# A change to a kernel

A Trainium2 kernel in raw Bass. Each change is traced through the code before it is run; then its result is given, and at the end why.

## The inputs

From the reference program:

~~~python
D_MODEL = 1024
BATCH = 1
SEQ = 512
DEPTH = 2
HEAD_DIM = 64
GROUP_HEADS = 4
GROUP_WIDTH = GROUP_HEADS * HEAD_DIM
N_GROUPS = 4
MIX_WIDTH = N_GROUPS * GROUP_WIDTH
BLOCK = 128
NEG_INF = -1e30
FOX_H = GROUP_HEADS
FOX_BIAS_INIT = 3.0
MLA_H = GROUP_HEADS
MLA_Q_RANK = D_MODEL // 4
MLA_KV_RANK = D_MODEL // 8
MLA_NOPE = HEAD_DIM
MLA_ROPE = HEAD_DIM // 2
MLA_V = HEAD_DIM
ROPE_THETA = 10000.0
SB_H = GROUP_HEADS
SWA_H = GROUP_HEADS
SWA_KV_H = 2
WINDOW = 128
D_FF = ((8 * D_MODEL + 767) // 768) * 256
ALPHA = (2.0 * DEPTH) ** 0.25
BETA = (8.0 * DEPTH) ** -0.25
SPLIT_SIZES = (
    FOX_H * HEAD_DIM, FOX_H * HEAD_DIM, FOX_H * HEAD_DIM, FOX_H,
    MLA_Q_RANK, MLA_KV_RANK, MLA_ROPE,
    SB_H * HEAD_DIM, SB_H * HEAD_DIM, SB_H * HEAD_DIM,
    SWA_H * HEAD_DIM, SWA_KV_H * HEAD_DIM, SWA_KV_H * HEAD_DIM,
)
IN_WIDTH = sum(SPLIT_SIZES)
MIX_WIDTH_2 = D_MODEL
DA_WIDTH = MIX_WIDTH_2 // 2
SC_WIDTH = MIX_WIDTH_2 // 4
DA_HEAD_DIM = 64
Q_BLOCK = 128
def setup_inputs(seed=0):
    out = dict(first_inputs(seed))
    for name, value in second_inputs(seed + 1).items():
        if name != "x":
            out[name + "_2"] = value
    return out
def setup_inputs(seed=0):
    import zlib
    import numpy as np
    out = dict(_drawn_inputs(seed))
    spreads = {}
    factors = {'fox_b_f': 26.392,
     'mla_g_q': 8.0,
     'mla_g_kv': 4.183,
     'swa_sinks': 3.68,
     'mix_g': 2.832,
     'ffn1_norm_2': 4.28,
     'lam_k1_2': 5.857,
     'lam_k2_2': 8.0,
     'subln_gain_2': 20.45,
     'lru_conv_b_2': 13.626,
     'lru_ba_2': 170.939,
     'lru_bx_2': 64.0,
     'ffn2_norm_2': 6.345,
     'final_norm_2': 21.102,
     'mix_norm_2': 3.077,
     'lru_wa_2': 3.109}
    for name, (base, spread) in spreads.items():
        noise = np.random.default_rng([zlib.crc32(name.encode()), seed]).standard_normal(out[name].shape)
        drawn = base * np.exp(spread * noise) if base else spread * noise
        out[name] = __import__('jax').numpy.asarray(drawn.astype(out[name].dtype))
    for name, factor in factors.items():
        out[name] = (out[name] * factor).astype(out[name].dtype)
    return out
~~~

## The kernel

This version passes the check below. Parts that the changes do not touch are left out, as marked.

~~~python
from contextlib import ExitStack, contextmanager
import math
import numpy as np
import concourse.bass as bass
from concourse import mybir
F32 = mybir.dt.float32
F32R = mybir.dt.float32r
ALU = mybir.AluOpType
ACT = mybir.ActivationFunctionType
AX = mybir.AxisListType
P = 128
D = 1024
S = 512
DEPTH = 2
HD = 64
DC = D // P
TT = S // P
FF = 2816
FC = FF // P
# ... lines 20 to 23 left out
SLOTS = 4
# ... lines 25 to 31 left out
C1 = dict(mix_g=0, ln1_g=8, ln1_b=16, ln2_g=24, ln2_b=32, g_q=40, g_kv=42, b_f=43, sink=44)
N1 = 48
C2 = dict(ffn1=0, mix=8, ffn2=16, sc_w=24, lru_w=30, lru_b=38, ba=40, bx=42, lam=44, subln=46,
# ... lines 35 to 37 left out
LAYERS = ("layer1", "layer2")
GROUPS = ("fox", "mla", "stick", "swa")
# ... lines 40 to 45 stand in the diff
    return [(c, None) for c in range(first)] + [(c, s) for s in range(2) for c in range(first, DC)]
def ln_key(tag, c, s, *name):
    return (*(name or LN_SOURCE[tag]), c) + (() if c < LN_HALVED[tag] else (s,))
# ... lines 49 to 53 left out
GROUP_ITEMS = 2 * TT
# ... lines 55 to 69 left out
    for key, begin, end in DIFF_FILLERS:
# ... lines 71 to 75 left out
    return next((key for key, _, end in DIFF_FILLERS if end == n), None)
# ... lines 77 to 88 left out
    for key, begin, end in FILLERS:
# ... lines 90 to 94 left out
    return next((key for key, _, end in FILLERS if end == n), None)
def group_at(n, behind):
    g, at = divmod(n - GROUP_ITEMS - behind, GROUP_ITEMS)
# ... lines 98 to 117 left out
    def within(self, layer, l):
        kept, self.lap = self.lap, (layer, l)
        yield
        self.lap = kept
    @contextmanager
    def loop(self, engine, name, rounds):
        with engine.Fori(0, rounds) as i:
            self.loops.append((name, rounds, i))
            for s in self.signals:
                s.enter()
            yield i
            for s in self.signals:
                s.leave(name, rounds)
            self.loops.pop()
class Signal:
    def __init__(self, counts, sem, name, credit=0):
        self.counts, self.sem, self.name, self.credit = counts, sem, name, credit
# ... lines 135 to 142 left out
        for key in mine:
# ... lines 144 to 146 left out
        self.counts.found[self.name] = self.events
# ... lines 148 to 151 left out
        if self.here(key) in known:
            return self.here(key)
        return key if key in known else next(k for k in ((layer, DEPTH - 1, key) for layer in LAYERS) if k in known)
    def done(self, key, n=1):
        key = self.here(key)
        assert key not in self.events, (self.name, key)
        self.total += n
        self.events[key] = [self.total, {}]
        self.open[-1].append(key)
        self.counts.found[self.name] = self.events
        return self.sem, n
    def number(self, key, rounds=None):
# ... lines 164 to 166 left out
        value, loops = self.counts.known[self.name][found]
# ... lines 168 to 171 left out
    def after(self, key, rounds=None):
        return self.sem, self.number(key, rounds)
    def before(self, key):
        return self.sem, self.number(key) - self.credit
    def carried(self, first, again):
        if not self.counts.known:
            return self.sem, 1
        layer, l = self.counts.lap
        return self.sem, self.count((layer, l - 1, again)) if l else self.number(first)
# ... lines 181 to 183 left out
        value, loops = self.counts.known[self.name][self.find(key)]
        assert all(each % depth == 0 for each, _ in loops.values()), (self.name, key, loops)
        return (value - self.credit - 1) % depth
def build(nc, t, known):
    counts = Counts(known)
    loop = counts.loop
    with ExitStack() as ctx:
# ... lines 191 to 195 left out
        counts.signals = []
# ... lines 197 to 200 left out
        resid = sb("resid", [P, DC, S])
# ... lines 202 to 204 left out
        ident = sb("ident", [P, P])
# ... lines 206 to 208 left out
        ones = sb("ones", [P, P])
        zero = sb("zero", [P, 2])
        par1 = sb("par1", [P, N1])
        par2 = sb("par2", [P, N2 + 2])
        small = sb("small", [P, 128])
# ... lines 214 to 217 left out
        ln_shift, ln_sum, ln_squares, ln_square = overlay(
            ("ln_shift", [P, S], F32), ("ln_sum", [P, S], F32), ("ln_squares", [P, S], F32),
            ("ln_square", [P, 2, S], F32))
        tails, = overlay(("tails", [P, 4, S], F32))
        _, t5_lo = overlay(("factor_kept", [P, S], F32), ("t5_lo", [P, 8, 256], F32R))
        sb("place_of_factors", [P, 5 * S])
        work = sb("work", [P, 4, S])
        xn_hi, xn_lo = overlay(("xn_hi", [P, DC, S], F32R), ("xn_lo", [P, DC, S], F32R))
# ... lines 226 to 234 left out
        _, probs, probs_t = overlay(("kept_through_attention", [P, 30, S], F32), ("probs", [P, 8, S], F32),
                                    ("probs_t", [P, 2, turned_at(TT), P], F32))
# ... lines 237 to 242 left out
        _, da_k, mix_hi_late, da_v, _, sc_c, factor_squared, lru_x, lru_g, xr, gate_r, _, _, mix_lo_heads = overlay(
# ... lines 244 to 256 left out
        sb("place_of_h", [P, 2 * FC * S])
        bank_a = [ctx.enter_context(nc.psum_tensor(f"bank_a{i}", [P, S], F32)) for i in range(2)]
        bank_v = [ctx.enter_context(nc.psum_tensor(f"bank_v{i}", [P, S], F32)) for i in range(2)]
        bank_s = [ctx.enter_context(nc.psum_tensor(f"bank_s{i}", [P, S], F32)) for i in range(4)]
        stat_bank = bank_s[3]
        out_in_scores = bank_s[2]
        def mix_row_bank(g):
            return bank_s[0] if g == 2 else bank_s[3]
        t5_dram = t["t5_rows"]
        def as_r(ap):
# ... lines 267 to 272 left out
        par2_in = signal("par2_in")
# ... lines 274 to 279 left out
        w_used = signal("w_used", SLOTS)
        sums = signal("sums")
        scores_ready = signal("scores_ready")
        turned = signal("turned")
        a_read = signal("a_read", 2)
        s_read = signal("s_read", 4)
        x_hi = signal("x_hi")
        squared = signal("squared")
        rooted = signal("rooted")
        affine = signal("affine")
        gated = signal("gated")
        act_step = signal("act_step")
        v_read = signal("v_read", 2)
        end_read = signal("end_read")
        x_lo = signal("x_lo")
        value = signal("value")
        centered = signal("centered")
        scaled = signal("scaled")
        diag_ready = signal("diag_ready")
        row_max = signal("row_max")
        probs_ready = signal("probs_ready")
        added = signal("added")
        product = signal("product")
        dve_step = signal("dve_step")
# ... lines 304 to 339 left out
        def _(pe):
            def a_bank(key):
                pe.wait_ge(*a_read.before(key))
                return bank_a[a_read.slot(key, 2)]
            def v_bank(key):
                pe.wait_ge(*v_read.before(key))
                return bank_v[v_read.slot(key, 2)]
# ... lines 347 to 358 left out
            def project(key, bank, wait=None, hi=xn_hi, lo=xn_lo):
                u = unit(key)
                b = bank(key)
                for c in range(DC):
                    if wait:
                        pe.wait_ge(*wait(c))
                    mm = mm3(b[:, :], *w_tile(u, c), hi[:, c, :], lo[:, c, :], c == 0, c == DC - 1)
                mm.then_inc(*w_used.done(key))
# ... lines 367 to 382 left out
            def token_sums(key, source, n=0, bank=stat_bank):
                for tile in range(TT):
                    mm = pe.matmul(bank[:, n + tile:n + tile + 1], source[:, tile * P:(tile + 1) * P],
                                   ones[:, 0:1], start=True, stop=True, skip_group_check=True)
                mm.then_inc(*sums.done(key))
            def spread(tag, groups=1, diagonal=diag):
                for g in range(groups):
# ... lines 390 to 398 stand in the diff
            def ln_shift_sum(tag):
                pe.wait_ge(*added.after((tag, "first")))
# ... lines 401 to 417 stand in the diff
                    u = w_used.slot(("wo", c), SLOTS)
                    for k in ks:
                        if c == 0:
                            pe.wait_ge(*x_lo.after(("mixnorm", k)))
# ... lines 422 to 445 left out
                for s, cut in enumerate(HALVES):
# ... lines 447 to 457 stand in the diff
                        for p, pair in enumerate(pairs):
                            c = n - p * lag
# ... lines 460 to 463 left out
                            for key, bank in pair:
                                if key not in units:
                                    units[key], banks[key] = unit(key), bank(key)
                                mm = mm3(banks[key][:, cut], *w_tile(units[key], c), xn_hi[:, c, cut], xn_lo[:, c, cut],
# ... lines 468 to 476 stand in the diff
                        key = (tag, "down", c, s) if len(halves) > 1 else (tag, "down", c)
                        b = v_bank(key)
                        for f in range(FC):
                            i = c * FC + f
# ... lines 481 to 501 stand in the diff
            def ffn(tag, split, stats):
                for k in range(2):
# ... lines 504 to 506 left out
                    project((tag, "up0", k), v_bank)
                    if k == 0:
# ... lines 509 to 514 stand in the diff
                for j in range(n):
                    mm = pe.transpose(b[:, j * P:(j + 1) * P], source[:, j * P:(j + 1) * P], ident[:, :])
# ... lines 517 to 745 left out
            for n in range(6):
# ... lines 747 to 749 left out
                    pe.matmul(out, rel_hi[rows, m, :], bucket_r[rows, cut], start=True, stop=False)
                    mm = pe.matmul(out, rel_lo[rows, m, :], bucket_r[rows, cut], start=False, stop=True)
# ... lines 752 to 758 stand in the diff
                token_sums(("lat", "sum", 0), mla_q[:, 0, :])
                pe.wait_ge(*squared.after(("lat", 2)))
# ... lines 761 to 789 left out
                    mm.then_inc(*(sums.done(("uv", n)) if n < 2 else w_used.done("ukv")))
# ... lines 791 to 802 stand in the diff
                spread("rms2")
                pe.wait_ge(*dve_step.after("lam_products"))
                pe.matmul(stat_bank[:, 8:10], ones[0:HD, :], small[0:HD, 64:66], start=True, stop=True,
                          skip_group_check=True).then_inc(*sums.done("lam_sums"))
# ... lines 807 to 835 left out
        def _(act):
            def a_bank(key):
                return bank_a[a_read.slot(key, 2)]
# ... lines 839 to 842 left out
            def square(key, source, out):
                act.activation(out, source, ACT.Square).then_inc(*squared.done(key))
# ... lines 845 to 851 left out
            def apply_norm(tag, groups, per, dest):
                for c in range(groups * per):
                    last = c % per == per - 1
# ... lines 855 to 863 left out
            def gained(tag, column, ready):
                for c in range(DC):
                    ready(c)
                    act.activation(xn_hi[:, c, :], resid[:, c, :], ACT.Copy, scale=par2[:, column + c:column + c + 1]
                                   ).then_inc(*x_hi.done((tag, c)))
# ... lines 869 to 875 stand in the diff
                    if c > 1:
# ... lines 877 to 903 stand in the diff
                    act.wait_ge(*w_used.after((tag, gate, k)))
                    act.activation(work[:, k, :], a_bank((tag, gate, k))[:, :], ACT.Silu
                                   ).then_inc(*a_read.done((tag, gate, k)))
                    act.wait_ge(*v_read.after((tag, up, k)))
                    act.activation(h_hi[:, at, :], work[:, 2 + k:3 + k, :], ACT.Copy
                                   ).then_inc(*x_hi.done((tag, h, k)))
                for k in range(2):
                    hidden(k, slice(k, k + 1), "gate0", "up0", "h0")
# ... lines 912 to 932 stand in the diff
                act.activation(slot[:, 0:n], b[:, 0:n], ACT.Exp, bias=small[:, 32 + item:33 + item],
# ... lines 934 to 1029 left out
            for l in counts.laps("layer1"):
# ... lines 1031 to 1075 left out
                keep_sums("swa", 3)
                mix_root(3, 1)
# ... lines 1078 to 1089 stand in the diff
                t5 = da_v[:, :, :].rearrange("p t c -> p (t c)").rearrange("p (m k) -> p m k", k=256)
                act.dma_start(t5, t["t5_skewed"]).then_inc(*par_in.done("tables2", 16))
# ... lines 1092 to 1170 left out
        def _(dve):
            def v_bank(key):
                return bank_v[v_read.slot(key, 2)]
            def step(ins, key):
                ins.then_inc(*dve_step.done(key))
                dve.wait_ge(*dve_step.after(key))
# ... lines 1177 to 1180 left out
            def split_lo_half(tag, c, s):
                dve.wait_ge(*x_hi.after((tag, c, s)))
                dve.tensor_tensor(xn_lo[:, c, HALVES[s]], resid[:, c, HALVES[s]], xn_hi[:, c, HALVES[s]].bitcast(F32),
                                  ALU.subtract).then_inc(*x_lo.done((tag, c, s)))
# ... lines 1185 to 1229 left out
            def gained_lo(tag, column, c):
                dve.wait_ge(*x_hi.after((tag, c)))
                dve.scalar_tensor_tensor(out=xn_lo[:, c, :], in0=resid[:, c, :], scalar=par2[:, column + c:column + c + 1],
                                         in1=xn_hi[:, c, :].bitcast(F32), op0=ALU.mult, op1=ALU.subtract
                                         ).then_inc(*x_lo.done((tag, c)))
                sum_squares(tag, c)
            def times_factor(out, signalled, ready, source=None):
                dve.wait_ge(*ready)
# ... lines 1238 to 1245 stand in the diff
                    dve.scalar_tensor_tensor(out=resid[:, c, :], in0=resid[:, c, :], scalar=ALPHA, in1=ln_shift[:, :],
                                             op0=ALU.mult, op1=ALU.add).then_inc(*dve_step.done((tag, "base", c)))
                def evict(c, s):
                    cut = ln_cut(s)
                    dve.wait_ge(*ready(c, s))
                    dve.wait_ge(*dve_step.after((tag, "base", c)))
                    dve.tensor_tensor(resid[:, c, cut], resid[:, c, cut], out_bank(c, s)[:, cut], ALU.add
                                      ).then_inc(*v_read.done(ln_key(tag, c, s)))
                def add_sum(c, s):
                    cut = ln_cut(s)
                    dve.wait_ge(*v_read.after(ln_key(tag, c, s)))
                    if c > 3:
                        dve.wait_ge(*added.after(ln_key(tag, c - 1, s, tag, "sum")))
                    dve.tensor_tensor(ln_sum[:, cut], (resid[:, 2, :] if c == 3 else ln_sum[:, :])[:, cut],
                                      resid[:, c, cut], ALU.add).then_inc(*added.done(ln_key(tag, c, s, tag, "sum")))
                def add_square(c, s):
                    cut = ln_cut(s)
                    dve.wait_ge(*squared.after(ln_key(tag, c, s, tag)))
                    if c > 1:
                        dve.wait_ge(*added.after(ln_key(tag, c - 1, s, tag, "squares")))
                    dve.tensor_tensor(ln_squares[:, cut], (ln_square[:, 0, :] if c == 1 else ln_squares[:, :])[:, cut],
# ... lines 1267 to 1298 stand in the diff
                                             op0=ALU.mult, op1=ALU.add).then_inc(*v_read.done(ln_key(tag, c, None)))
                dve.wait_ge(*v_read.after(ln_key(tag, 1, None)))
                dve.tensor_tensor(work[:, 3, :], resid[:, 0, :], resid[:, 1, :], ALU.add).then_inc(*added.done((tag, "first")))
# ... lines 1302 to 1304 left out
                evict(2, None)
# ... lines 1306 to 1331 stand in the diff
                    dve.wait_ge(*w_used.after((tag, up, k)))
                    dve.tensor_tensor(work[:, 2 + k, :], work[:, k, :], v_bank((tag, up, k))[:, :], ALU.mult
                                      ).then_inc(*v_read.done((tag, up, k)))
                    hidden_lo(tag, k, at, h)
                for k in range(2):
                    hidden(k, slice(k, k + 1), "gate0", "up0", "h0")
                with loop(dve, tag, FC // 2 - 1) as i:
                    for k in range(2):
                        hidden(k, bass.ds(i * 2 + (2 + k), 1), "gate", "up", "h")
            def hidden_lo(tag, k, at, h):
# ... lines 1342 to 1363 stand in the diff
            def down(tag, after_chunk):
                for c in range(DC):
                    key = (tag, "down", c)
                    dve.wait_ge(*down_ready(tag, c))
                    dve.scalar_tensor_tensor(out=resid[:, c, :], in0=v_bank(key)[:, :], scalar=0.5,
                                             in1=resid[:, c, :], op0=ALU.mult, op1=ALU.add).then_inc(*v_read.done(key))
                    after_chunk(c)
            def keep(key, ready, out, rows=slice(0, P), n=S):
                dve.wait_ge(*ready.after(key))
                dve.tensor_copy(out, v_bank(key)[rows, 0:n]).then_inc(*v_read.done(key))
# ... lines 1374 to 1510 left out
            for l in counts.laps("layer1"):
# ... lines 1512 to 1570 left out
                for h in range(4):
                    r = slice(h * ROPE, (h + 1) * ROPE)
                    ins = dve.tensor_tensor(work[64:96, h, :], b[r, :], rope[r, 1, :], ALU.mult)
# ... lines 1574 to 1580 left out
                mix_diagonals(3, 1)
                mix_apply(3)
# ... lines 1583 to 1594 stand in the diff
                                            par2[0:HD, C2[k]:C2[k] + 1], ALU.mult)
                ins.then_inc(*dve_step.done("lam_products"))
# ... lines 1597 to 1792 left out
    pairs = [0, 2, 1, 3]
# ... lines 1794 to 1796 left out
        cut = dict(zip("fq fk fv fg cq ckv kr sq sk sv wq wk wv".split(), np.split(
            w, np.cumsum([256, 256, 256, 4, 256, 128, 32, 256, 256, 256, 256, 128]), axis=1)))
        first = np.zeros((D, P), np.float32)
# ... lines 1800 to 1833 left out
    pairs = [0, 2, 1, 3]
    par1 = np.zeros((DEPTH, P, N1), np.float32)
    par2 = np.zeros((DEPTH + 1, P, N2 + 2), np.float32)
# ... lines 1837 to 1850 left out
        for name, source in (("ffn1", "ffn1_norm_2"), ("mix", "mix_norm_2"), ("ffn2", "ffn2_norm_2"),
                             ("lru_b", "lru_conv_b_2"), ("lam", "lru_lambda_2"), ("subln", "subln_gain_2")):
# ... lines 1853 to 1867 left out
    par2[DEPTH] = par2[DEPTH - 1]
    return par1, par2, lru_w
def _tables():
    at = np.arange(P)
# ... lines 1872 to 1878 left out
    scale = f32(96.0 ** -0.5)
# ... lines 1880 to 1890 left out
    return dict(ident=np.eye(P, dtype=f32), mask=causal, strict=strict,
                bucket_of=bucket_of, rope=np.ascontiguousarray(rope), alibi=np.ascontiguousarray(alibi))
def arrays(inputs):
    a = {k: np.asarray(v) for k, v in inputs.items()}
    par1, par2, lru_w = _parameters(a)
# ... lines 1896 to 1898 left out
def program(nc, ins):
    t = {name: nc.dram_tensor(f"in_{name}", a.shape, F32, kind="ExternalInput").ap() for name, a in ins.items()}
    t["out"] = nc.dram_tensor("out_0", (P, DC, S), F32, kind="ExternalOutput").ap()
    rows = nc.dram_tensor("t5_rows", (8, P, T5W), F32, kind="Internal")
# ... lines 1903 to 1908 left out
    ins = arrays(inputs)
# ... lines 1910 to 1918 left out
~~~

## The check

Each version is built for the chip and then run in the instruction-level simulator with its race detector on. The run must end, and the outputs must be finite and agree with the reference within bounds. A version can fail by a data race, a semaphore race, a deadlock, NaN or inf, wrong values, a read of memory that it has not written, or a refusal by the build. The simulator fills memory that was never written with NaN and refuses most reads of bytes that still belong to an earlier tile.

## Change 1, to the kernel above

~~~diff
--- before.py
+++ after.py
@@ -40,6 +40,7 @@
 T5W = 3 * P
 HALVES = (slice(0, S // 2), slice(S // 2, S))
 LN_HALVED = dict(ln1=DC - 2, ln2=DC - 1)
+LN_LAG = 3
 LN_SOURCE = dict(ln1=("wo",), ln2=("ffn", "down"))
 def ln_parts(tag):
     first = LN_HALVED[tag]
@@ -390,9 +391,9 @@
                     pe.wait_ge(*diag_ready.after((tag, g)))
                     pe.matmul(bank_s[g][:, :], ones[:, :], diagonal[:, g * TT:(g + 1) * TT, :], start=True, stop=True
                               ).then_inc(*sums.done((tag, "spread", g)))
-            def square_sums(tag, wait=None):
+            def square_sums(tag, wait=None, source=work[:, 2, :]):
                 pe.wait_ge(*(wait or added.after((tag, DC - 1))))
-                token_sums((tag, "sum"), work[:, 2, :])
+                token_sums((tag, "sum"), source)
             def early_sums(tag, ready, source):
                 pe.wait_ge(*ready)
                 token_sums((tag, "sum"), source, 0, a_bank(tag))
@@ -401,17 +402,25 @@
                 pe.matmul(bank_s[0][:, :], ones[:, :], work[:, 3, :], start=True, stop=True
                           ).then_inc(*sums.done((tag, "shift")))
             def ln_stats(tag, s):
-                cut = HALVES[s]
-                b = bank_s[1 + s]
-                pe.wait_ge(*added.after(ln_key(tag, DC - 2, s, tag, "sum")))
-                pe.matmul(b[:, HALVES[0]], ones[:, :], ln_sum[:, cut], start=True, stop=False)
-                pe.wait_ge(*v_read.after(ln_key(tag, DC - 1, s)))
-                pe.matmul(b[:, HALVES[0]], ones[:, :], resid[:, DC - 1, cut], start=False, stop=True)
-                pe.wait_ge(*added.after(ln_key(tag, DC - 2, s, tag, "squares")))
-                pe.matmul(b[:, HALVES[1]], ones[:, :], ln_squares[:, cut], start=True, stop=False)
-                pe.wait_ge(*squared.after(ln_key(tag, DC - 1, s, tag)))
-                pe.matmul(b[:, HALVES[1]], ones[:, :], ln_square[:, (DC - 1) % 2, cut], start=False, stop=True
-                          ).then_inc(*sums.done((tag, "stats", s)))
+                pairs = (((ln_sum[:, :], added.after(ln_key(tag, DC - 2, s, tag, "sum"))),
+                          (resid[:, DC - 1, :], v_read.after(ln_key(tag, DC - 1, s)))),
+                         ((ln_squares[:, :], added.after(ln_key(tag, DC - 2, s, tag, "squares"))),
+                          (ln_square[:, (DC - 1) % 2, :], squared.after(ln_key(tag, DC - 1, s, tag)))))
+                for n, pair in enumerate(pairs):
+                    for _, ready in pair:
+                        pe.wait_ge(*ready)
+                    for t in range(2):
+                        column = bank_s[0][:, 4 * s + 2 * n + t:4 * s + 2 * n + t + 1]
+                        tile = slice((2 * s + t) * P, (2 * s + t + 1) * P)
+                        for k, (source, _) in enumerate(pair):
+                            mm = pe.matmul(column, source[:, tile], ones[:, 0:1], start=k == 0, stop=k == 1,
+                                           skip_group_check=True)
+                mm.then_inc(*sums.done((tag, "stats", s)))
+            def ln_spread(tag, s):
+                for n, name in enumerate(("rstd", "offset")):
+                    pe.wait_ge(*diag_ready.after((tag, name, s)))
+                    pe.matmul(bank_s[1 + s][:, HALVES[n]], ones[:, :], work[:, 2 + s, HALVES[n]], start=True, stop=True,
+                              skip_group_check=True).then_inc(*sums.done((tag, name, s)))
             def project_out(tag):
                 banks = [v_bank(("wo", 0)), None, out_in_scores]
                 def chunks(c, ks):
@@ -447,11 +456,11 @@
                     for c, u in zip((DC - 2, DC - 1), used):
                         b = v_bank(("wo", c, s))
                         for k in range(DC):
+                            if s == 1 and k == 5:
+                                (ln_stats if c == DC - 2 else ln_spread)(tag, 0)
                             mm = mm3(b[:, cut], *w_tile(u, k), xn_hi[:, k, cut], xn_lo[:, k, cut], k == 0, k == DC - 1)
                         mm.then_inc(*(w_used.done(("wo", c)) if s else sums.done(("wo", c, s))))
-                        if s == 1 and c == DC - 2:
-                            ln_stats(tag, 0)
-            def project_halves(pairs, wait, lag, between=None):
+            def project_halves(pairs, wait, lag, stats=None, spread_factors=None):
                 units, banks = {}, {}
                 for s, cut in enumerate(HALVES):
                     for n in range(DC + lag):
@@ -468,9 +477,11 @@
                                          c == 0, c == DC - 1)
                                 if s == 1 and c == DC - 1:
                                     mm.then_inc(*w_used.done(key))
-                        if between and s == 0 and n == lag:
-                            between()
-            def down(tag, norm=None):
+                        if stats and s == 0 and n == 1:
+                            stats()
+                        if spread_factors and s == 0 and n == DC:
+                            spread_factors()
+            def down(tag, norm=None, done=1):
                 for c in range(DC):
                     halves = HALVES if norm and c == DC - 1 else (slice(0, S),)
                     for s, cut in enumerate(halves):
@@ -481,21 +492,23 @@
                             if i % 8 == 0 and s == 0:
                                 unit((tag, "wd", i // 8))
                             u = w_used.slot((tag, "wd", i // 8), SLOTS)
-                            if c == 0:
-                                pe.wait_ge(*(x_lo.after((tag, "h", f % 2), f // 2 - 1) if f > 1 else x_lo.after((tag, "h0", f))))
+                            if c == 0 and f < 2 * done:
+                                pe.wait_ge(*x_lo.after((tag, f"h{f // 2}", f % 2)))
+                            elif c == 0:
+                                pe.wait_ge(*x_lo.after((tag, "h", f % 2), f // 2 - done))
                             mm = mm3(b[:, cut], *w_tile(u, i % 8), h_hi[:, f, cut], h_lo[:, f, cut], f == 0, f == FC - 1)
                             if i % 8 == 7 and s == len(halves) - 1:
                                 mm.then_inc(*w_used.done((tag, "wd", i // 8)))
                             elif f == FC - 1:
                                 mm.then_inc(*sums.done(key))
-                            if s == 1 and f == 8:
+                            if s == 1 and f == 5:
                                 ln_stats(norm, 0)
+                            if s == 1 and f == 17:
+                                ln_spread(norm, 0)
                     if norm and c == 2:
                         ln_shift_sum(norm)
-                if norm:
-                    ln_stats(norm, 1)
-            def ffn_rest(tag):
-                with loop(pe, tag, FC // 2 - 1):
+            def ffn_rest(tag, done=1):
+                with loop(pe, tag, FC // 2 - done):
                     for k in range(2):
                         project((tag, "gate", k), a_bank)
                         project((tag, "up", k), v_bank)
@@ -509,6 +522,25 @@
                         spread(stats[0])
                 ffn_rest(tag)
                 down(tag)
+            def ffn_halves(tag):
+                project_halves([[((tag, "gate0", k), a_bank), ((tag, "up0", k), v_bank)] for k in range(2)],
+                               lambda c, s: x_lo.after(("ln2", c, s)), LN_LAG, *late_half("ln2", "layer1", DEPTH - 1))
+                project((tag, "gate1", 0), a_bank)
+                square_sums("rms1", added.after(("first", DC - 1)), ln_sum[:, :])
+                project((tag, "up1", 0), v_bank)
+                spread("rms1")
+                project((tag, "gate1", 1), a_bank)
+                project((tag, "up1", 1), v_bank)
+                ffn_rest(tag, 2)
+                down(tag, None, 2)
+            def late_half(tag, layer, l):
+                def stats():
+                    with counts.within(layer, l):
+                        ln_stats(tag, 1)
+                def spread_factors():
+                    with counts.within(layer, l):
+                        ln_spread(tag, 1)
+                return stats, spread_factors
             def turn(key, source, n):
                 pe.wait_ge(*probs_ready.after(key))
                 b = a_bank(key)
@@ -752,7 +784,8 @@
                 mm.then_inc(*sums.done(("t5", n)))
             for l in counts.laps("layer1"):
                 project_halves(((("kr", v_bank), (("c", 0), a_bank)), ((("c", 1), a_bank), (("fk", 0), v_bank))),
-                               lambda c, s: x_lo.carried(("in1", c, s), ("ln2", c, s)), 4)
+                               lambda c, s: x_lo.carried(("in1", c, s), ("ln2", c, s)), LN_LAG,
+                               *(late_half("ln2", "layer1", l - 1) if l else ()))
                 project(("c", 2), a_bank)
                 project(("fq", 0), a_bank)
                 pe.wait_ge(*added.after(("lat", "pair")))
@@ -791,12 +824,15 @@
                 attention()
                 project_out("ln1")
                 project_halves([[(("ffn", "gate0", k), a_bank), (("ffn", "up0", k), v_bank)] for k in range(2)],
-                               lambda c, s: x_lo.after(("ln1", c, s)), 4, lambda: ln_stats("ln1", 1))
+                               lambda c, s: x_lo.after(("ln1", c, s)), LN_LAG, *late_half("ln1", "layer1", l))
                 ffn_rest("ffn")
                 down("ffn", "ln2")
             for l in counts.laps("layer2"):
-                ffn("ffn1", lambda c: x_lo.carried(("first", c), ("next", c)),
-                    ("rms1", added.carried(("first", DC - 1), ("next", DC - 1))))
+                if l == 0:
+                    ffn_halves("ffn1")
+                else:
+                    ffn("ffn1", lambda c: x_lo.carried(("next", c), ("next", c)),
+                        ("rms1", added.carried(("next", DC - 1), ("next", DC - 1))))
                 project(("lg", 0), a_bank, is_split("rms2"))
                 square_sums("rms2")
                 project(("lg", 1), a_bank)
@@ -869,7 +905,7 @@
                     if c >= 2:
                         act.wait_ge(*added.after((tag, max(c - 2, 1))))
                     square((tag, c), resid[:, c, :], work[:, c % 2, :])
-            def norm_ln(tag, columns):
+            def norm_ln(tag, columns, last=False):
                 g, b = (C1[x] for x in columns)
                 def square_of(c, s):
                     act.wait_ge(*(centered.after((tag, c)) if c < 2 else v_read.after(ln_key(tag, c, s))))
@@ -877,27 +913,32 @@
                         act.wait_ge(*added.after(ln_key(tag, max(c - 2, 1), s, tag, "squares")))
                     square(ln_key(tag, c, s, tag), resid[:, c, ln_cut(s)], ln_square[:, c % 2, ln_cut(s)])
                 def factors(s):
-                    mean, var = work[:, 2, HALVES[s]], work[:, 3, HALVES[s]]
-                    act.wait_ge(*dve_step.after((tag, "mean", s)))
-                    act.activation(var, mean, ACT.Square).then_inc(*act_step.done((tag, "mean2", s)))
                     act.wait_ge(*dve_step.after((tag, "var", s)))
-                    act.activation(var, var, ACT.Sqrt).then_inc(*rooted.done((tag, s)))
-                def apply(s):
+                    act.activation(small[:, 16 * s + 8:16 * s + 10], small[:, 16 * s + 6:16 * s + 8], ACT.Sqrt
+                                   ).then_inc(*rooted.done((tag, s)))
+                def apply(s, at):
                     cut = HALVES[s]
-                    factors(s)
                     for c in range(DC):
                         gain, bias = par1[:, g + c:g + c + 1], par1[:, b + c:b + c + 1]
+                        hi_gain, hi_bias = (small[:, 64 + c:65 + c], small[:, 72 + c:73 + c]) if last else (gain, bias)
                         act.wait_ge(*scaled.after((tag, c, s)))
-                        act.activation(xn_hi[:, c, cut], resid[:, c, cut], ACT.Identity, scale=gain, bias=bias
+                        act.activation(xn_hi[:, c, cut], resid[:, c, cut], ACT.Identity, scale=hi_gain, bias=hi_bias
                                        ).then_inc(*x_hi.done((tag, c, s)))
                         act.activation(resid[:, c, cut], resid[:, c, cut], ACT.Identity, scale=gain, bias=bias
                                        ).then_inc(*affine.done((tag, c, s)))
-                        if s == 0 and c == 1:
-                            square_of(DC - 1, 1)
-                for c, s in ln_parts(tag)[:-1]:
+                        if c in at:
+                            at[c]()
+                act.activation(small[:, 30:31], ones[:, 0:1], ACT.Sqrt).then_inc(*act_step.done((tag, "root_table")))
+                early = ln_parts(tag).index((DC - 1, 0)) + 1
+                for c, s in ln_parts(tag)[:early]:
                     square_of(c, s)
-                apply(0)
-                apply(1)
+                factors(0)
+                for c, s in ln_parts(tag)[early:-1]:
+                    square_of(c, s)
+                if last:
+                    act.wait_ge(*dve_step.after((tag, "gained")))
+                apply(0, {1: lambda: square_of(DC - 1, 1), 4: lambda: factors(1)})
+                apply(1, {})
                 act.wait_ge(*affine.after((tag, DC - 1, 1)))
             def ffn(tag):
                 def hidden(k, at, gate, up, h):
@@ -912,21 +953,27 @@
                 with loop(act, tag, FC // 2 - 1) as i:
                     for k in range(2):
                         hidden(k, bass.ds(i * 2 + (2 + k), 1), "gate", "up", "h")
-            def ffn_scaled(tag, stats):
+            def ffn_scaled(tag, stats, done=1):
+                def leave_bank(key):
+                    act.wait_ge(*w_used.after(key))
+                    act.activation(work[:, key[2], :], a_bank(key)[:, :], ACT.Copy).then_inc(*a_read.done(key))
+                for k in range(2 * (done - 1)):
+                    leave_bank((tag, "gate0", k))
                 root(stats, 1)
                 def hidden(k, at, gate, up, h):
                     key = (tag, gate, k)
-                    act.wait_ge(*w_used.after(key))
-                    act.activation(work[:, k, :], a_bank(key)[:, :], ACT.Copy).then_inc(*a_read.done(key))
+                    if done == 1 or gate != "gate0":
+                        leave_bank(key)
                     act.wait_ge(*value.after(key))
                     act.activation(work[:, k, :], work[:, k, :], ACT.Silu).then_inc(*gated.done(key))
                     act.wait_ge(*product.after((tag, h, k)))
                     act.activation(h_hi[:, at, :], work[:, 2 + k:3 + k, :], ACT.Copy).then_inc(*x_hi.done((tag, h, k)))
-                for k in range(2):
-                    hidden(k, slice(k, k + 1), "gate0", "up0", "h0")
-                with loop(act, tag, FC // 2 - 1) as i:
+                for n in range(done):
                     for k in range(2):
-                        hidden(k, bass.ds(i * 2 + (2 + k), 1), "gate", "up", "h")
+                        hidden(k, slice(2 * n + k, 2 * n + k + 1), f"gate{n}", f"up{n}", f"h{n}")
+                with loop(act, tag, FC // 2 - done) as i:
+                    for k in range(2):
+                        hidden(k, bass.ds(i * 2 + (2 * done + k), 1), "gate", "up", "h")
             def exp_item(key, slot, n, item):
                 act.wait_ge(*row_max.after(key))
                 b = bank_s[s_read.slot(key, 4)]
@@ -1078,12 +1125,15 @@
                 mix_hi_of(3)
                 norm_ln("ln1", ("ln1_g", "ln1_b"))
                 ffn("ffn")
-                norm_ln("ln2", ("ln2_g", "ln2_b"))
-            act.wait_ge(*par2_in.after("first"))
-            act.wait_ge(*x_lo.after(("ln2", DC - 1, 1)))
-            gained("first", C2["ffn1"], lambda c: None)
+                norm_ln("ln2", ("ln2_g", "ln2_b"), l == DEPTH - 1)
+            act.wait_ge(*sums.after(("ln2", "stats", 1)))
+            for c in range(DC):
+                act.wait_ge(*affine.after(("ln2", c, 1)))
+                if c >= 2:
+                    act.wait_ge(*added.after(("first", max(c - 2, 1))))
+                square(("first", c), resid[:, c, :], ln_square[:, c % 2, :])
             for l in counts.laps("layer2"):
-                ffn_scaled("ffn1", "rms1")
+                ffn_scaled("ffn1", "rms1", 1 if l else 2)
                 gained("rms2", C2["mix"], lambda c: act.wait_ge(*v_read.after(("ffn1", "down", c))))
                 root("rms2", 1)
                 act.dma_start(lru_w[:, :, :], t["lru_w"][l]).then_inc(*lru_in.done("lru_w", 16))
@@ -1238,8 +1288,7 @@
                 dve.tensor_tensor(out, out if source is None else source, scale_by[:, :], ALU.mult).then_inc(*signalled)
             def col(par, table, name, c=0):
                 return par[:, table[name] + c:table[name] + c + 1]
-            def norm_ln(tag, ready):
-                rstd, offset, mean, var = (work[:, n, :] for n in range(4))
+            def norm_ln(tag, ready, last=False):
                 def out_bank(c, s):
                     return out_in_scores if (tag, c) == ("ln1", 2) else v_bank(ln_key(tag, c, s))
                 def base(c):
@@ -1267,32 +1316,53 @@
                                       ln_square[:, c % 2, cut], ALU.add
                                       ).then_inc(*added.done(ln_key(tag, c, s, tag, "squares")))
                 def factors(s):
+                    mean, square, less, var, root, rstd, offset = (small[:, 16 * s + n:16 * s + n + 2]
+                                                                   for n in (0, 2, 4, 6, 8, 10, 12))
+                    dve.wait_ge(*sums.after((tag, "stats", s)))
+                    step(dve.tensor_scalar(mean, bank_s[0][:, 4 * s:4 * s + 2], 1.0 / D, None, ALU.mult), (tag, "mean", s))
+                    dve.tensor_scalar(square, bank_s[0][:, 4 * s + 2:4 * s + 4], 1.0 / D, 1e-5, ALU.mult, ALU.add
+                                      ).then_inc(*dve_step.done((tag, "square", s)))
+                    step(dve.scalar_tensor_tensor(out=less, in0=mean, scalar=-1.0, in1=mean, op0=ALU.mult, op1=ALU.mult),
+                         (tag, "less", s))
+                    dve.tensor_tensor(var, square, less, ALU.add).then_inc(*dve_step.done((tag, "var", s)))
+                    dve.wait_ge(*rooted.after((tag, s)))
+                    step(dve.reciprocal(rstd, root), (tag, "rstd", s))
+                    dve.scalar_tensor_tensor(out=offset, in0=mean, scalar=-1.0, in1=rstd, op0=ALU.mult, op1=ALU.mult
+                                             ).then_inc(*dve_step.done((tag, "offset", s)))
+                    for n, (name, factor_of) in enumerate((("rstd", rstd), ("offset", offset))):
+                        dve.wait_ge(*dve_step.after((tag, name, s)))
+                        for t in range(2):
+                            at = slice((2 * n + t) * P, (2 * n + t + 1) * P)
+                            ins = dve.tensor_scalar(work[:, 2 + s, at], ident[:, :], factor_of[:, t:t + 1], None, ALU.mult)
+                        ins.then_inc(*diag_ready.done((tag, name, s)))
+                def split_lo_gained(c, s):
+                    dve.wait_ge(*x_hi.after((tag, c, s)))
+                    dve.scalar_tensor_tensor(out=xn_lo[:, c, HALVES[s]], in0=resid[:, c, HALVES[s]],
+                                             scalar=col(par2, C2, "ffn1", c), in1=xn_hi[:, c, HALVES[s]].bitcast(F32),
+                                             op0=ALU.mult, op1=ALU.subtract).then_inc(*x_lo.done((tag, c, s)))
+                def apply(s, at):
                     cut, b = HALVES[s], bank_s[1 + s]
-                    dve.wait_ge(*sums.after((tag, "stats", s)))
-                    step(dve.tensor_scalar(mean[:, cut], b[:, HALVES[0]], 1.0 / D, None, ALU.mult), (tag, "mean", s))
-                    step(dve.tensor_scalar(rstd[:, cut], b[:, HALVES[1]], 1.0 / D, 1e-5, ALU.mult, ALU.add),
-                         (tag, "square", s))
-                    dve.wait_ge(*act_step.after((tag, "mean2", s)))
-                    dve.tensor_tensor(var[:, cut], rstd[:, cut], var[:, cut], ALU.subtract).then_inc(*dve_step.done((tag, "var", s)))
-                    dve.wait_ge(*rooted.after((tag, s)))
-                    step(dve.reciprocal(rstd[:, cut], var[:, cut]), (tag, "rstd", s))
-                    step(dve.scalar_tensor_tensor(out=offset[:, cut], in0=mean[:, cut], scalar=-1.0, in1=rstd[:, cut],
-                                                  op0=ALU.mult, op1=ALU.mult), (tag, "offset", s))
-                def apply(s, after_two=None):
-                    cut = HALVES[s]
+                    dve.wait_ge(*sums.after((tag, "rstd", s)))
                     for n in range(DC + 3):
                         if n < DC:
-                            dve.tensor_tensor(resid[:, n, cut], resid[:, n, cut], rstd[:, cut], ALU.mult
+                            dve.tensor_tensor(resid[:, n, cut], resid[:, n, cut], b[:, HALVES[0]], ALU.mult
                                               ).then_inc(*dve_step.done((tag, "times", n, s)))
                         if 1 <= n <= DC:
+                            if n == 1:
+                                dve.wait_ge(*sums.after((tag, "offset", s)))
                             dve.wait_ge(*dve_step.after((tag, "times", n - 1, s)))
-                            dve.tensor_tensor(resid[:, n - 1, cut], resid[:, n - 1, cut], offset[:, cut], ALU.add
+                            dve.tensor_tensor(resid[:, n - 1, cut], resid[:, n - 1, cut], b[:, HALVES[1]], ALU.add
                                               ).then_inc(*scaled.done((tag, n - 1, s)))
                         if n >= 3:
                             dve.wait_ge(*affine.after((tag, n - 3, s)))
-                            split_lo_half(tag, n - 3, s)
-                        if n == 1 and after_two:
-                            after_two()
+                            (split_lo_gained if last else lambda c, s: split_lo_half(tag, c, s))(n - 3, s)
+                        if n in at:
+                            at[n]()
+                if last:
+                    dve.tensor_tensor(small[:, 64:72], par1[:, C1["ln2_g"]:C1["ln2_g"] + DC],
+                                      par2[:, C2["ffn1"]:C2["ffn1"] + DC], ALU.mult)
+                    dve.tensor_tensor(small[:, 72:80], par1[:, C1["ln2_b"]:C1["ln2_b"] + DC],
+                                      par2[:, C2["ffn1"]:C2["ffn1"] + DC], ALU.mult).then_inc(*dve_step.done((tag, "gained")))
                 for c in range(2):
                     dve.wait_ge(*ready(c, None))
                     dve.scalar_tensor_tensor(out=resid[:, c, :], in0=resid[:, c, :], scalar=ALPHA, in1=out_bank(c, None)[:, :],
@@ -1306,26 +1376,28 @@
                 for c in range(2):
                     dve.tensor_tensor(resid[:, c, :], resid[:, c, :], ln_shift[:, :], ALU.add).then_inc(*centered.done((tag, c)))
                 late = LN_HALVED[tag] < DC - 1
-                for c, s in ln_parts(tag)[2:-1]:
+                early = ln_parts(tag).index((DC - 1, 0)) + 1
+                for c, s in ln_parts(tag)[2:early]:
                     if c > 2:
                         evict(c, s)
-                    if s != 1 and c < DC - 1:
+                    if c < DC - 1:
                         base(c + 1)
                     if 3 <= c < DC - 1:
                         add_sum(c, s)
                     if s is None or c == DC - 2:
-                        if s != 1:
-                            add_square(c - 1, None)
-                    if c == (DC - 1 if late else DC - 2):
-                        add_square(DC - 2, s)
+                        add_square(c - 1, None)
+                    if c == DC - 1:
+                        add_square(DC - 2, 0 if late else None)
                 factors(0)
+                if late:
+                    evict(DC - 2, 1)
+                    add_sum(DC - 2, 1)
                 def last_part():
                     evict(DC - 1, 1)
                     if late:
                         add_square(DC - 2, 1)
-                apply(0, last_part)
-                factors(1)
-                apply(1)
+                apply(0, {1: last_part, 5: lambda: factors(1)})
+                apply(1, {})
             def ffn(tag):
                 def hidden(k, at, gate, up, h):
                     dve.wait_ge(*a_read.after((tag, gate, k)))
@@ -1342,22 +1414,29 @@
                 dve.wait_ge(*x_hi.after((tag, h, k)))
                 dve.tensor_tensor(h_lo[:, at, :], work[:, 2 + k:3 + k, :], h_hi[:, at, :].bitcast(F32),
                                   ALU.subtract).then_inc(*x_lo.done((tag, h, k)))
-            def ffn_scaled(tag, stats):
+            def ffn_scaled(tag, stats, done=1):
+                for k in range(2 * (done - 1)):
+                    keep((tag, "up0", k), w_used, work[:, 2 + k, :])
                 factor(stats)
                 def hidden(k, at, gate, up, h):
                     times_factor(work[:, k, :], value.done((tag, gate, k)), a_read.after((tag, gate, k)))
-                    times_factor(work[:, 2 + k, :], v_read.done((tag, up, k)), w_used.after((tag, up, k)),
-                                 v_bank((tag, up, k))[:, :])
-                    dve.wait_ge(*v_read.after((tag, up, k)))
+                    if done == 1 or gate != "gate0":
+                        times_factor(work[:, 2 + k, :], v_read.done((tag, up, k)), w_used.after((tag, up, k)),
+                                     v_bank((tag, up, k))[:, :])
+                        dve.wait_ge(*v_read.after((tag, up, k)))
+                    else:
+                        times_factor(work[:, 2 + k, :], value.done((tag, up, k)), v_read.after((tag, up, k)))
+                        dve.wait_ge(*value.after((tag, up, k)))
                     dve.wait_ge(*gated.after((tag, gate, k)))
                     dve.tensor_tensor(work[:, 2 + k, :], work[:, k, :], work[:, 2 + k, :], ALU.mult
                                       ).then_inc(*product.done((tag, h, k)))
                     hidden_lo(tag, k, at, h)
-                for k in range(2):
-                    hidden(k, slice(k, k + 1), "gate0", "up0", "h0")
-                with loop(dve, tag, FC // 2 - 1) as i:
+                for n in range(done):
                     for k in range(2):
-                        hidden(k, bass.ds(i * 2 + (2 + k), 1), "gate", "up", "h")
+                        hidden(k, slice(2 * n + k, 2 * n + k + 1), f"gate{n}", f"up{n}", f"h{n}")
+                with loop(dve, tag, FC // 2 - done) as i:
+                    for k in range(2):
+                        hidden(k, bass.ds(i * 2 + (2 * done + k), 1), "gate", "up", "h")
             def down_ready(tag, c):
                 end = c * FC + FC - 1
                 return w_used.after((tag, "wd", end // 8)) if end % 8 == 7 else sums.after((tag, "down", c))
@@ -1583,12 +1662,18 @@
                 mix_lo_group(3)
                 norm_ln("ln1", lambda c, s: sums.after(("wo", c, s)) if s == 0 else w_used.after(("wo", c)))
                 ffn("ffn")
-                norm_ln("ln2", lambda c, s: sums.after(("ffn", "down", c, s)) if s == 0 else down_ready("ffn", c))
-            dve.wait_ge(*par2_in.after("first"))
-            for c in range(DC):
-                gained_lo("first", C2["ffn1"], c)
+                if l == DEPTH - 1:
+                    dve.wait_ge(*par2_in.after("first"))
+                norm_ln("ln2", lambda c, s: sums.after(("ffn", "down", c, s)) if s == 0 else down_ready("ffn", c),
+                        l == DEPTH - 1)
+            for c in range(1, DC):
+                dve.wait_ge(*squared.after(("first", c)))
+                if c > 1:
+                    dve.wait_ge(*added.after(("first", c - 1)))
+                dve.tensor_tensor(ln_sum[:, :], ln_square[:, 0, :] if c == 1 else ln_sum[:, :], ln_square[:, c % 2, :],
+                                  ALU.add).then_inc(*added.done(("first", c)))
             for l in counts.laps("layer2"):
-                ffn_scaled("ffn1", "rms1")
+                ffn_scaled("ffn1", "rms1", 1 if l else 2)
                 down("ffn1", lambda c: gained_lo("rms2", C2["mix"], c))
                 for m, (q, k) in enumerate((("lq1", "lk1"), ("lq2", "lk2"))):
                     ins = dve.tensor_tensor(small[0:HD, 64 + m:65 + m], par2[0:HD, C2[q]:C2[q] + 1],
~~~

### Trace

1. Hunks in order.
 - `LN_LAG = 3` is new.
 - `square_sums` takes a source.
 - `ln_stats` sums tokens into `bank_s[0]` columns 4s to 4s+3.
 - `ln_spread` is new: two matmuls of `work[:, 2 + s, ...]` into the two halves of `bank_s[1 + s]`.
 - `project_out` and `down` call both for half 0. `project_halves` gets two callbacks for half 1.
 - `ffn_rest`, `down` and `ffn_scaled` take `done`. `ffn_halves` and `late_half` are new.
 - ACT: the root goes to `small`, a dummy Sqrt writes `small[:, 30:31]`, the last ln2 uses gains in `small[:, 64:80]`, and squares for "first" go to `ln_square`.
 - DVE: factors are two columns wide in `small`, diagonals go to `work[:, 2 + s, :]`, `apply` reads `bank_s[1 + s]` directly, and "first" sums go to `ln_sum`.

2. Statistics columns. For s=0 the columns are 0,1 (sums) and 2,3 (squares); for s=1 they are 4,5 and 6,7. Each column gets two matmuls, k=0 with `start` and k=1 without, back to back. The k=1 matmul finds its own column's bit set and adds. A later `start` clears the bank's bits but no data, and no group is left open. DVE reads `4 * s:4 * s + 2` and `+2:+4`, so the widths agree.

3. Can PE write `bank_s[0]` while DVE reads it? DVE reads for s=0 inside `factors(0)`. The next PE write there is `ln_stats(tag, 1)`, issued after `ln_spread(tag, 0)`, which waits for `diag_ready.after((tag, "offset", 0))`. That increment follows the reads and the waits on their results. For s=1, `spread("rms1")` waits for a later diagonal. Both are closed.

4. Does half 1 deadlock?
 - PE runs c=0 and c=1 of half 0, then `stats()` at n == 1. Those need `x_lo` of chunks 0 and 1, which DVE gives at n=3 and n=4.
 - `last_part` at n=1 has already evicted (7,1), and ACT squares it after c=1. At n=5 DVE enters `factors(1)` and waits for stats 1.
 - ACT enters its own `factors(1)` after c=4, which needs `scaled` of chunk 4. DVE issues that at n=5, before `at[n]()`.
 - PE spreads half 1 at n == 8, after `x_lo` of (7,0), which does not depend on that spread. No cycle appears.

5. Half 0 of ln1: `ln_stats` sits at c=6, s=1, k=5 and needs evict (7,0), `add_sum(6, 0)` and `add_square(6, 0)`. All are in the DVE loop up to `early` = 8. `ln_spread` at c=7, k=5 needs only `factors(0)`, which comes before evict (6,1). ACT issues `factors(0)` before square (6,1). For ln2, f=5 and f=17 lie in the second half of c=7, and (6, None) is squared and added before. Closed.

6. `small`. Per s the slots are mean 0, square 2, less 4, var 6, root 8, rstd 10 and offset 12. s=1 uses 16 to 29, so 30 is free of them. `square` is read after `step` on "less", a later count on the same signal. The root is read after `rooted`, and the offset diagonal after `dve_step`. ACT reads 64 to 79 after "gained". Other users of columns 0 to 31 are mostly in lines left out.

7. `work[:, 2 + s, :]`. The shift matmul read `work[:, 3, :]` and DVE used its result before `factors(1)` rewrites that row. After the spread, DVE next writes `work[:, 2:4, :]` behind `sums.after((tag, "offset", s))`. ACT reaches later work through `affine`. Ordered.

8. The spread bank. PE issues, for n=0, a matmul into `bank_s[1 + s][:, HALVES[0]]` with `sums.done((tag, "rstd", s))`. For n=1 it waits for `diag_ready.after((tag, "offset", s))` and writes `bank_s[1 + s][:, HALVES[1]]`. On DVE, `factors` produces both diagonals before `apply` starts. `apply` then waits only for "rstd" and issues `dve.tensor_tensor(resid[:, n, cut], resid[:, n, cut], b[:, HALVES[0]], ALU.mult)` at n=0. The wait on "offset" stands at `if n == 1:`, after the reads of n=0 and of n=1.

9. Does anything else order those reads against the offset matmul? PE's wait is on a diagonal already written when DVE enters `apply`, so PE does not wait for the read. DVE's wait is for the first matmul only. The first increment releases DVE just as PE moves to the second matmul. Both touch `bank_s[1]` for s=0, or `bank_s[2]` for s=1, on all 128 partitions. The bytes differ: columns 0 to 255 against 256 to 511. The Trainium skill's "PSUM — Partial Sum Buffer" says that a TensorE write and a VectorE read in one bank and quadrant collide even at disjoint columns, and that guarding must go by bank. So this is an unordered bank conflict. It recurs for s=1: PE reaches that spread after `x_lo` of (7,0), DVE's last operation of `apply(0, ...)`, so DVE is already waiting.

10. Is there an escape by timing? Diagonal "offset" takes two short DVE operations, while the fp32 spread of 256 columns must finish before DVE is released. PE is ready at once for the second matmul. Overlap is the expected case, and no semaphore forbids it.

11. "first" sums. ACT starts after `sums.after(("ln2", "stats", 1))`, so PE has finished with `ln_square` and `ln_sum`. Square c=2 reuses slot 0 after `added` of c=1; c=3 reuses slot 1 after the same sum; c=4 waits for c=2. PE reads `ln_sum` after `added` of chunk 7. Ordered.

12. `ffn_halves`. `gate1` needs an a bank: ACT `leave_bank` frees `gate0` before `root`. `up1` needs a v bank: DVE `keep` frees `up0` before `factor`. Loop rounds are 9, with hidden indices 4 to 21, and `down` waits at `f // 2 - 2`. The last ln2 folds the ffn1 gain into `xn_hi`, and `split_lo_gained` subtracts it from `resid` times that gain, so the values are consistent. The weight loader is left out; the order of units on PE is unchanged.

13. Weighing. Numbers, waits and lifetimes hold in the printed lines. The one fault found is step 8: the offset matmul writes a bank while the first multiply reads its other half, first met in ln1 of the first lap, half 0. The remaining doubt is whether the detector judges by bank or only by bytes; the check names bank conflicts. The forecast is a data race by PSUM bank conflict.

Verdict before the run: it fails with a data race (chance of passing: 42 in 100).

### Result

The version failed with a data race.

~~~text
PsumBankConflict: PSUM bank conflict (core 0): DVE READ(bank_s1) and the earlier PE WRITE(bank_s1) both use PSUM bank 5, partitions 0-31, and nothing orders them: the earlier instruction is PE instruction #1454 and engine DVE is only synchronized with PE instructions through #1453.
Prior Instruction I-1941 :  PE Matmult wait:S[diag_ready]>=8 out=[dt.float32@bank_s1_set+256:[[512, 128], [1, 256]]] in=[dt.float32@work_set+1280:[[2048, 128], [1, 256]], dt.float32@ones_set:[[128, 128], [1, 128]]] start_tensor_calc=True stop_tensor_calc=True tile_size=(128, 128) tile_position=(0, 0)  update:S[sums]++1
Current Instruction I-14279 : DVE TensorTensor wait:S[sums]>=47 out=[dt.float32@resid_set:[[4096, 128], [1, 256]]] in=[dt.float32@resid_set:[[4096, 128], [1, 256]], dt.float32@bank_s1_set:[[512, 128], [1, 256]]] op=AluOpType.mult  update:S[dve_step]++1
~~~

## Trying a fix

Steps 8 and 9 found this: PE #1454 is the offset matmul at `bank_s1_set+256`; the DVE multiply reads columns 0 to 255 after `sums` >= 47, covering only #1453. Waiting for "offset" before the first read covers both halves and both banks.

~~~diff
--- before.py
+++ after.py
@@ -1343,5 +1343,5 @@
                 def apply(s, at):
                     cut, b = HALVES[s], bank_s[1 + s]
-                    dve.wait_ge(*sums.after((tag, "rstd", s)))
+                    dve.wait_ge(*sums.after((tag, "offset", s)))
                     for n in range(DC + 3):
                         if n < DC:
@@ -1349,6 +1349,4 @@
                                               ).then_inc(*dve_step.done((tag, "times", n, s)))
                         if 1 <= n <= DC:
-                            if n == 1:
-                                dve.wait_ge(*sums.after((tag, "offset", s)))
                             dve.wait_ge(*dve_step.after((tag, "times", n - 1, s)))
                             dve.tensor_tensor(resid[:, n - 1, cut], resid[:, n - 1, cut], b[:, HALVES[1]], ALU.add
~~~

PE signals "offset" after "rstd" on the same `sums`, so one wait orders both matmuls before every read in `apply`. The offset matmul needs only a diagonal that `factors` has finished, so no cycle arises, and no count moves. The remaining risk is a second fault that this conflict hid, since the run stopped in an ln1 half 0: left-out users of `small`, or the new "first" and `ffn_halves` path. That risk is moderate, and passing is more likely. Chance of passing: 77 in 100.

The patched version passed the check.

The run confirms that waiting for "offset" before the first read removes the conflict for both halves, and no second fault showed; the patched version was not run on a chip. It cures the fault and keeps the statistics, diagonals and halves of the change. The first two multiplies can no longer overlap the offset matmul, and that overlap was the conflict itself. A single PE signal after both spreads would supply the same order. The risk named for left-out users of `small` was a guess, and the run showed no fault there.

## Why change 1 failed

The rule that decides the case is in the Trainium skill's page "PSUM — Partial Sum Buffer": a TensorE write and a VectorE read in one bank and quadrant conflict even at disjoint columns. Before the change DVE waited for "stats", signalled after the last matmul into `bank_s[1 + s]`, before it read either half. A chip would be exposed too, since the page measured `PSUM_COLLISION` and wrong read data when such accesses overlap. This kernel on a chip: not run.

The trace in hindsight. The forecast was right. Steps 8 and 9 decided it and hold. One remark is false: step 13 says that the check names bank conflicts, but the printed check lists a data race and no bank conflict, so its text could not settle that doubt. The run did: the detector judges by bank, naming bank 5, partitions 0-31. The recounts hold: `early` is 8 for both norms, the statistics fill columns 0 to 7 of `bank_s[0]`, and `FC // 2 - 2` gives 9 rounds with indices 4 to 21. Step 3 is too general for s=1: `spread("rms1")` follows only the last ln2. After ln1 the next printed write to `bank_s[0]` is `ln_shift_sum("ln2")`, which waits for a later DVE sum, so that case is ordered too. Step 9's repeat at s=1 is not shown by the failing run, and the patched version orders that pair as well. Step 6 on other users of `small` and step 12 on the weight loader rested on left-out lines. No run named a second fault.

To carry over. When a reader is released after the first of two matmuls into one PSUM bank, check whether the second is also ordered against the read, either before it or after it; disjoint columns do not separate TensorE and VectorE within a bank and quadrant.
